# A change to a kernel

A Trainium2 kernel in raw Bass. Each change is traced through the code before it is run; then its result is given, and at the end why.

## The inputs

From the reference program:

~~~python
D_MODEL = 1024
BATCH = 1
SEQ = 256
DEPTH = 2
N_MIXERS = 2
N_ATTN_LAYERS = (DEPTH + 1) // 2
N_HGRN_LAYERS = DEPTH // 2
ATT_HEADS = 16
ATT_HEAD_DIM = 64
ATT_KV_HEADS = 2
Q_LORA_RANK = 256
IDX_HEADS = 8
IDX_DIM = 128
INDEX_TOPK = 256
Q_BLOCK = 128
ATT_KV_DIM = ATT_KV_HEADS * ATT_HEAD_DIM
ATT_IN_DIM = Q_LORA_RANK + 2 * ATT_KV_DIM + IDX_DIM + IDX_HEADS
HGRN_EXPAND = 128
HGRN_HEADS = D_MODEL // HGRN_EXPAND
HGRN_F_DIM = HGRN_HEADS * HGRN_EXPAND
HGRN_V_DIM = D_MODEL // HGRN_HEADS
HGRN_CHUNK = 64
HGRN_IN_DIM = 2 * HGRN_F_DIM + D_MODEL + D_MODEL
D_FF = -(-8 * D_MODEL // (3 * 256)) * 256
ROPE_THETA = 500000.0
ATT_ROT_DIM = ATT_HEAD_DIM // 4
IDX_ROT_DIM = IDX_DIM // 4
DEEPNORM_ALPHA = (2 * DEPTH) ** 0.25
DEEPNORM_BETA = (8 * DEPTH) ** -0.25
LN_EPS = 1e-5
RMS_EPS = 1e-6
DEPTH_2 = 1
N_HEADS = 16
HEAD_DIM = D_MODEL // N_HEADS
D_FF_2 = ((8 * D_MODEL // 3 + 255) // 256) * 256
CONV_WIDTH = 3
MOBA_BLOCK = 256
MOBA_TOPK = 3
MOBA_QCHUNK = 32
def setup_inputs(seed=0):
    out = dict(first_inputs(seed))
    for name, value in second_inputs(seed + 1).items():
        if name != "x":
            out[name + "_2"] = value
    return out
def setup_inputs(seed=0):
    import zlib
    import numpy as np
    out = dict(_drawn_inputs(seed))
    spreads = {}
    factors = {'att_g_cq': 8.0,
     'att_g_ik': 8.0,
     'att_b_ik': 8.0,
     'hgrn_lb_logits': 4.135,
     'hgrn_g_norm': 8.0,
     'attn_norm_2': 7.371,
     'ffn_norm_2': 3.898,
     'conv_b_2': 3.909,
     'final_norm_2': 2.871}
    for name, (base, spread) in spreads.items():
        noise = np.random.default_rng([zlib.crc32(name.encode()), seed]).standard_normal(out[name].shape)
        drawn = base * np.exp(spread * noise) if base else spread * noise
        out[name] = __import__('jax').numpy.asarray(drawn.astype(out[name].dtype))
    for name, factor in factors.items():
        out[name] = (out[name] * factor).astype(out[name].dtype)
    return out
~~~

## The kernel

This version passes the check below. Parts that the changes do not touch are left out, as marked.

~~~python
from contextlib import ExitStack
import numpy as np
import concourse.bass as bass
from concourse import mybir
F32 = mybir.dt.float32
F32R = mybir.dt.float32r
I32 = mybir.dt.int32
U8 = mybir.dt.uint8
ALU = mybir.AluOpType
ACT = mybir.ActivationFunctionType
AXX = mybir.AxisListType.X
P = 128
T = 256
RT = T // P
D = 1024
KT = D // P
HALF = D // 2
# ... lines 18 to 32 left out
HH, DH = 8, 128
CHUNK = 64
PAIRS = 8
OUT_AFTER = (2, 4, 6, 7)
LEVELS = 7
MASKED = 4
# ... lines 39 to 58 left out
def weight_units(w):
# ... lines 60 to 62 left out
    def down(m, tiles):
        v = m.rearrange("(t p) n -> p t n", p=P)
        return [[(0, 2, D, v[:, 2 * j:2 * j + 2, :])] for j in range(tiles // 2)]
    w_in = w["att_w_in"]
    a = up(w_in, 0)
# ... lines 68 to 74 stand in the diff
    for c in (0, 2, 4, 1, 3, 5):
        m += up(w["w_qkv_2"], 512 * c)
    m += down(w["w_o_2"], 8)
    return a, h, m
N_A, N_H, N_M, N_F = 9, 20, 16, 3 * NFF
U_IN, U_IQ, U_UQ, U_AO = 0, 3, 4, 5
U_F0 = N_A
U_H = U_F0 + N_F
U_HO = U_H + 16
U_F1 = U_H + N_H
U_M = U_F1 + N_F
# ... lines 86 to 88 left out
class Chain:
    def __init__(self, eng, sem):
        self.eng, self.sem, self.n = eng, sem, 0
# ... lines 92 to 95 left out
    def __call__(self, ins):
        self.eng.wait_ge(self.sem, self.mark(ins))
def build(nc, w, out):
    ctx = ExitStack()
    with ctx:
        def sb(name, shape, dt=F32):
            return ctx.enter_context(nc.sbuf_tensor(name, shape, dt))
        sems = {}
        def S(name):
            if name not in sems:
                sems[name] = ctx.enter_context(nc.semaphore(name))
            return sems[name]
# ... lines 108 to 112 left out
        h = sb("h", [P, RT, D])
# ... lines 114 to 117 left out
        gvec = sb("gvec", [P, D])
# ... lines 119 to 125 left out
        work = sb("work", [P, 24500])
# ... lines 127 to 129 left out
        def flat(ap):
            return ap.rearrange("p a b -> p (a b)")
# ... lines 132 to 142 left out
        PG = ctx.enter_context(nc.psum_tensor("PG", [P, 2, 512], F32))
        PA = ctx.enter_context(nc.psum_tensor("PA", [P, 4, 512], F32))
        TB = ctx.enter_context(nc.psum_tensor("TB", [P, 2, 512], F32))
# ... lines 146 to 192 left out
        vi = carve(RT, D)
        sg = carve(RT, D)
        fT = carve(HH, T)
        kTh = carve(HH, T)
        qTh = carve(HH, T)
        qd = carve(HH, T)
        decay = [fT]
# ... lines 200 to 203 left out
        oh = qh
        sqh = flat(qd).rearrange("p (a b) -> p a b", a=RT)
        ssq = carve(16)
        gno = carve(DH)
# ... lines 208 to 229 left out
        ev = {}
        n = 0
        turned_p, turned_o = {"": [], "2": []}, {"": [], "2": []}
        for name, k in (("x", 4), ("c0", 2), ("cq", 1), ("ki", 2), ("qi", 4), ("q", 4), ("heads", ""),
                        ("n1", 4), ("f0", 2 * NFF), ("n2", 4), ("hf", 4), ("hk", 4), ("hq", 4), ("ho", 4), ("n3", 4),
                        ("f1", 2 * NFF), ("y1", 4), ("q2a", 2), ("k2a", 2), ("heads", "2"),
                        ("y2", 4), ("f2", 2 * NFF)):
            if name == "heads":
                for p in range(PAIRS):
                    turned_p[k] += [n, n + 1]
                    n += 2
                    if p == 2 and k:
                        ev["q2b"], ev["k2b"] = n, n + 2
# ... lines 243 to 247 left out
            ev[name] = n
            n += k
        def bc(row, n_):
            return bass.AP(row.tensor, row.offset, [[0, n_]] + [list(x) for x in row.ap])
# ... lines 252 to 261 left out
        def freed(eng, e):
            eng.wait_ge(bank_free(e), e // 2 + 1)
        def quarter(q):
            return slice(q * UNIT // 4, (q + 1) * UNIT // 4)
        def rope(eng, link, x, heads, half, c0):
            n_ = heads * half
            cos = trig[:, :, 0, c0:c0 + half].unsqueeze(2).broadcast_to([P, RT, heads, half])
            sin = trig[:, :, 1, c0:c0 + half].unsqueeze(2).broadcast_to([P, RT, heads, half])
            x1, x2 = x[:, :, :, 0:half], x[:, :, :, half:2 * half]
            r = [t[:, :, 0:n_].rearrange("p r (g c) -> p r g c", g=heads) for t in (rt1, rt2, rt3, rt4)]
            eng.tensor_tensor(r[0], x1, cos, ALU.mult)
            eng.tensor_tensor(r[1], x2, sin, ALU.mult)
            eng.tensor_tensor(r[2], x2, cos, ALU.mult)
# ... lines 275 to 285 stand in the diff
                if u >= RING:
                    sp.wait_ge(S("w_used"), u - RING + 1)
            def load(u):
                slot_free(u)
                for o, t, c, view in units[u]:
# ... lines 291 to 297 left out
            def load_down(slot, i, down):
                dst = raw[:, slot, :].rearrange("p (t c) -> p t c", t=2)
                v = down.rearrange("(g t p) n -> p g t n", p=P, t=2)[:, bass.ds(i, 1), :, :]
                sp.dma_start(dst, v.rearrange("p g t n -> p (g t) n")).then_inc(S(f"w_loaded{slot}"), 16)
            def ffn(U, gate, val, down):
# ... lines 303 to 305 left out
                for i in range(1, NFF):
# ... lines 307 to 312 left out
                    load_down(u % RING, i - 1, down)
                slot_free(U + N_F - 1)
                load_down((U + N_F - 1) % RING, NFF - 1, down)
            hv = w["x"].rearrange("(r p) n -> p r n", p=P)
            sp.dma_start(h[:, 0, :], hv[:, 0, :]).then_inc(S("x_loaded0"), 16)
            for u in range(2):
                _, tiles, cols, view = units[u][0]
                for g, landed_ in enumerate((f"first_loaded{u}", f"w_loaded{u}")):
                    dst = raw[:, u, g * UNIT // 2:(g + 1) * UNIT // 2].rearrange("p (t c) -> p t c", c=cols)
# ... lines 322 to 328 left out
            ffn(U_F1, *w["ffn1"])
# ... lines 330 to 338 left out
        def _(pool):
# ... lines 340 to 381 left out
            pool.dma_start(rel_dram, relv[0:HQ, :].unsqueeze(1).broadcast_to([HQ, P, REL_W]))\
# ... lines 383 to 389 left out
            for f in range(2):
                pool.wait_ge(S("q_a"), f + 1)
                q_half = qr[:, :, f * HALF:(f + 1) * HALF].rearrange("p r (g c) -> p r g c", g=HQ // 2)
# ... lines 393 to 409 left out
            pool.dma_start(gno, bc(w["hgrn_g_norm"], P)).then_inc(S("lb_loaded"), 16)
# ... lines 411 to 413 left out
            hf = flat(qd)[:, 0:P]
            for n_ in range(MASKED):
                m = 1 << n_
# ... lines 417 to 419 left out
                v3 = hf.rearrange("p (b q) -> p b q", q=2 * m)
                link(pool.affine_select(out=v3, in_=v3, compare_op=ALU.is_ge, fill=0.0, base=0,
                                        pattern=[[-2 * m, nb], [0, 2 * m]], channel_multiplier=1))
                link(pool.affine_select(out=v3, in_=v3, compare_op=ALU.is_ge, fill=0.0, base=m - 1,
                                        pattern=[[2 * m, nb], [0, 2 * m]], channel_multiplier=-1))
# ... lines 425 to 432 stand in the diff
                power(C_LN[2][r])
            load_gb(3)
            pool.dma_start(gatt, bc(w["attn_norm_2"], P)).then_inc(S("gatt"), 16)
            for k in C_YLN + C_YRMS:
                power(k)
# ... lines 438 to 446 left out
            def gate_value(i):
                freed(pool, ev["f2"] + 2 * i + 1)
# ... lines 449 to 456 left out
        for u in range(U_ALL + RING):
            two = any(U <= u < U + N_F and (u - U < 2 or ((u - U) % 3 != 1 and u != U + N_F - 1))
                      for U in (U_F0, U_F1, U_F2))
# ... lines 460 to 463 left out
        def hi(u):
            if u >= U_ALL:
                return
            s, g = u % RING, u % HRING
            nc.scalar.wait_ge(S(f"w_loaded{s}"), landed[u])
            if u >= HRING:
                nc.scalar.wait_ge(S("w_used"), u - HRING + 1)
            n_ = unit_len(u)
            nc.scalar.activation(whi[:, g, 0:n_], raw[:, s, 0:n_], ACT.Copy).then_inc(S("w_hi"), 1)
        def lo(u):
            if u >= U_ALL:
                return
            s, g = u % RING, u % HRING
            n_ = unit_len(u)
            nc.vector.wait_ge(S("w_hi"), u + 1)
            nc.vector.tensor_tensor(wlo[:, s, 0:n_], raw[:, s, 0:n_], whi[:, g, 0:n_].bitcast(F32),
                                    ALU.subtract).then_inc(S("w_lo"), 1)
        def hi_quarter(u, q):
# ... lines 482 to 485 left out
            ins = nc.scalar.activation(whi[:, g, quarter(q)], raw[:, s, quarter(q)], ACT.Copy)
# ... lines 487 to 495 left out
        @block.scalar
        def _(act):
            ac = nc.scalar
            link = Chain(act, S("act_chain"))
            def turned(e):
# ... lines 501 to 508 stand in the diff
                      .then_inc(S("x_hi"), 1)
            def x_hi_rows(name, r):
                for g in range(2):
                    e = ev[name] + 2 * r + g
                    turned(e)
                    ac.activation(xhi[:, 4 * g:4 * g + 4, r * P:(r + 1) * P],
                                  TB[:, e % 2, :].rearrange("p (k c) -> p k c", k=4), ACT.Copy)\
                      .then_inc(S("x_hi"), 1)
            squared = [0]
            def row_squares(r, ready):
                for f in range(2):
# ... lines 520 to 523 left out
                    ac.activation(squares[:, f, :], h[:, r, f * HALF:(f + 1) * HALF], ACT.Square,
                                  accum_out=ve[:, 8 + 2 * r + f:9 + 2 * r + f]).then_inc(S("h_sq"), 1)
            def copy_turned(name, dst, tiles=range(0, KT, 2)):
                for j, k in enumerate(tiles):
                    e = ev[name] + (k // 2 if name in ("hf", "hk") else j)
                    turned(e)
                    ac.activation(flat(dst[:, k:k + 2, :]), TB[:, e % 2, :], ACT.Copy)\
                      .then_inc(bank_free(e), 1)
            def out_hi(tag, g):
                e = turned_o[tag][g]
                turned(e)
                ac.activation(flat(xhi[:, 2 * g:2 * g + 2, :]), TB[:, e % 2, :], ACT.Copy).then_inc(S("x_hi"), 1)
            def attention(tag, probs_made):
                def probs(hd):
                    act.wait_ge(S("amin" + tag), 2 * hd + 2)
                    for r, (a, b) in enumerate(((0, 128), (128, 384))):
                        ac.activation(pr[:, hd % 4, a:b], pr[:, hd % 4, a:b], ACT.Exp, scale=-1.0,
# ... lines 541 to 544 left out
                for p in range(PAIRS):
# ... lines 546 to 550 left out
                    ac.activation(pT[:, hd % 4, :], TB[:, e % 2, 0:384], ACT.Copy).then_inc(S("odd_turned" + tag), 1)
# ... lines 552 to 554 left out
            def ffn(k, U, name):
                T0 = ev[name]
                def f_hi(i):
                    for f in range(2):
                        act.wait_ge(S("t_full"), i * 2 + (T0 + f + 1))
                        ac.activation(fhi[:, f, :], TB[:, (T0 + f) % 2, 0:T], ACT.Copy).then_inc(S("x_hi"), 1)
                def gates(i, u):
# ... lines 562 to 565 left out
                    ac.activation(fe, sums[:, 0:2, 0:FC], ACT.Sigmoid).then_inc(S("gate"), 1)
                def gate_row(r):
                    ac.activation(fe[:, r, :], PG[:, r, 0:FC], ACT.Sigmoid).then_inc(S("gate" if r else "gate_rows"), 1)
                def f_hi_row(r):
                    e = T0 + 2 * (NFF - 1) + r
                    turned(e)
                    ac.activation(xhi[:, 0:2, r * P:(r + 1) * P], TB[:, e % 2, 0:T].rearrange("p (f c) -> p f c", f=2),
                                  ACT.Copy).then_inc(S("x_hi"), 1)
# ... lines 574 to 599 left out
            for u in range(2):
                act.wait_ge(S(f"first_loaded{u}"), 16)
                ac.activation(whi[:, u, first], raw[:, u, first], ACT.Copy).then_inc(S("first_hi"), 1)
                act.wait_ge(S(f"w_loaded{u}"), landed[u])
                ac.activation(whi[:, u, second], raw[:, u, second], ACT.Copy).then_inc(S("w_hi"), 1)
# ... lines 605 to 610 left out
            ac.activation(pin[:, :, 0:512], PG[:, :, :], ACT.Copy).then_inc(S("pin"), 1)
# ... lines 612 to 618 left out
            ac.activation(flat(xhi[:, 0:2, :]), TB[:, ev["cq"] % 2, :], ACT.Copy).then_inc(S("x_hi"), 1)
            hi(5)
            full(U_IQ)
            ac.activation(qi[:, 0, :], flat(PA[:, 0:2, :]), ACT.Copy).then_inc(S("qi_a"), 1)
            e = ev["ki"]
            turned(e)
            ac.activation(flat(kT), TB[:, e % 2, :], ACT.Copy).then_inc(bank_free(e), 1)
            turned(e + 1)
            ac.activation(kiT, TB[:, (e + 1) % 2, 0:T], ACT.Copy).then_inc(bank_free(e + 1), 1)
            copy_turned("qi", qiT)
            hi(6)
            for hd in range(HI):
# ... lines 631 to 633 left out
                ac.activation(relu[:, hd % 2, :], PA[:, hd % 4, 0:384], ACT.Relu).then_inc(S("relu"), 1)
# ... lines 635 to 663 left out
            ac.activation(lb, lb1, ACT.Sigmoid, scale=-1.0).then_inc(S("lb_sig"), 1)
            def gate(dst, j, ps, what):
                ac.activation(dst[:, :, j * HALF:(j + 1) * HALF], ps, ACT.Sigmoid).then_inc(S(what), 1)
            hi(U_H + 3)
            full(U_H + 1)
            gate(kr, 0, PG[:, :, :], "f_sig")
# ... lines 670 to 672 left out
            gate(kr, 1, PA[:, 0:2, :], "f_sig")
# ... lines 674 to 676 left out
            gate(qh, 0, PA[:, 2:4, :], "q_sig")
            hi(U_H + 8)
            copy_turned("hf", fT, (0, 2))
            hi(U_H + 9)
            full(U_H + 7)
            gate(qh, 1, PG[:, :, :], "q_sig")
            copy_turned("hf", fT, (4, 6))
            hi(U_H + 10)
            copy_turned("hk", kTh, (0, 2))
            hi(U_H + 11)
            copy_turned("hk", kTh, (4, 6))
            full(U_H + 9)
            ac.activation(vi[:, :, 0:HALF], PA[:, 0:2, :], ACT.Copy).then_inc(S("vi"), 1)
            hi(U_H + 12)
            copy_turned("hq", qTh)
            hi(U_H + 13)
            def take(i):
                m = 1 << i
                for b in range(4):
                    act.wait_ge(S("lv_full"), 4 * i + b + 1)
                    for o in range(0, P, 2 * m):
                        src = PA[o:o + m, b, 0:4 * CHUNK].rearrange("p (g c) -> p g c", g=4)[:, :, o // 2:o // 2 + m]
                        last = ac.activation(aT[o:o + m, 0:2, 2 * b:2 * b + 2, o + m:o + 2 * m]
                                             , src.rearrange("p (r c) m -> p r c m", r=2), ACT.Copy)
# ... lines 701 to 726 stand in the diff
            x_hi_rows("n3", 1)
            ffn(1, U_F1, "f1")
            hi(U_M + 2)
            normed = lambda r, f: act.wait_ge(S("norm"), 4 * 3 + 2 * r + f + 1)
            row_squares(0, normed)
# ... lines 732 to 735 left out
            def qkv_rows(c):
                full(U_M + 2 * c + 1)
                for r in range(RT):
                    dst = dsts[c % 3][:, r, (c // 3) * HALF:(c // 3 + 1) * HALF]
                    scale = rstd[:, r:r + 1] if c % 3 else ve[:, 4 + r:5 + r]
                    last = ac.activation(dst, PA[:, 2 * (c % 2) + r, :], ACT.Copy, scale=scale)
# ... lines 742 to 796 left out
            def conv_first(i):
# ... lines 798 to 800 left out
                for s in range(2):
                    act.wait_ge(S("t_full"), i * 2 + (T0 + s + 1))
                    for f in range(2):
                        ac.activation(cv[:, 2 * s + f, :], TB[:, (T0 + s) % 2, f * T:(f + 1) * T], ACT.Identity,
                                      scale=cwi[:, 2, s, f:f + 1], bias=cwi[:, 3, s, f:f + 1])\
                          .then_inc(S("conv0"), 1)
            def conv_gate(i):
                freed(act, T0 + 2 * i + 1)
                ac.activation(ce, cv[:, 0:2, :], ACT.Sigmoid).then_inc(S("cgate"), 1)
            def conv_hi(i):
# ... lines 811 to 814 left out
                ac.activation(dst[:, 0:2, :], fhT, ACT.Copy).then_inc(S("c_hi"), 1)
# ... lines 816 to 836 left out
        def _(vec):
# ... lines 838 to 841 left out
            def full(u):
                vec.wait_ge(S("w_used"), u + 1)
            nxhi = [0]
            def lo_of_bank(dst, e, src_hi):
                nxhi[0] += 1
# ... lines 847 to 854 stand in the diff
                    nxhi[0] += 1
                    vec.wait_ge(S("x_hi"), nxhi[0])
                    parts = (z[:, 4 * g:4 * g + 4, r * P:(r + 1) * P] for z in (xlo, xhi))
                    dst, src_hi = parts
                    e = ev[name] + 2 * r + g
                    bank = TB[:, e % 2, :].rearrange("p (k c) -> p k c", k=4)
                    ve_.tensor_tensor(dst, bank, src_hi.bitcast(F32), ALU.subtract).then_inc(bank_free(e), 1)
            def out_lo(tag, g):
                lo_of_bank(flat(xlo[:, 2 * g:2 * g + 2, :]), turned_o[tag][g], flat(xhi[:, 2 * g:2 * g + 2, :]))
            def attention(tag, bias, first_minima):
                def minima(hd):
                    vec.wait_ge(S("logit" + tag), hd // 2 + 1)
                    for r, (a, b) in enumerate(((0, 128), (128, 384))):
                        ve_.tensor_tensor_reduce(pr[:, hd % 4, a:b], PG[:, hd % 2, a:b], bias(hd, r), 1.0, 3e38,
                                                 ALU.add, ALU.min, amin[:, hd, r:r + 1])\
                           .then_inc(S("amin" + tag), 1)
                def turn_out(hd):
                    e = turned_p[tag][hd]
                    turned(e)
                    ve_.tensor_copy(pT[:, hd % 4, :], TB[:, e % 2, 0:384]).then_inc(S("even_turned" + tag), 1)
                def reciprocals(p):
                    heads = slice(2 * p, 2 * p + 2)
                    vec.wait_ge(S("prob" + tag), 4 * p + 4)
                    return link.mark(ve_.reciprocal(arec[:, heads, :], asum[:, heads, :]))
                def output(hd):
                    e = turned_p[tag][hd]
                    vec.wait_ge(S("pv" + tag), hd + 1)
                    ve_.tensor_tensor(orow[:, :, HD * hd:HD * hd + HD],
                                      TB[:, e % 2, 384:512].rearrange("p (r c) -> p r c", r=RT),
                                      arec[:, hd, :].unsqueeze(2).broadcast_to([P, RT, HD]), ALU.mult)\
# ... lines 885 to 980 left out
            def ffn(k, U, name):
                T0 = ev[name]
                x0 = nxhi[0]
                def f_lo(i):
                    for f in range(2):
                        vec.wait_ge(S("x_hi"), i * 2 + (x0 + f + 1))
# ... lines 987 to 1001 left out
                def f_lo_row(r):
                    e = T0 + 2 * (NFF - 1) + r
                    rows = slice(r * P, (r + 1) * P)
                    vec.wait_ge(S("x_hi"), x0 + 2 * NFF - 1 + r)
# ... lines 1006 to 1058 left out
            ve_.tensor_copy(relT[0:BUCKETS, :], TB[0:BUCKETS, e % 2, 0:HQ]).then_inc(bank_free(e), 1)
# ... lines 1060 to 1073 left out
            ve_.tensor_scalar(relv[0:HQ, 0:T], PA[0:HQ, 2, 0:T], -1.0, None, ALU.mult).then_inc(S("relv"), 1)
# ... lines 1075 to 1101 left out
            ve_.tensor_copy(qi[:, 1, :], flat(PA[:, 2:4, :])).then_inc(S("qi_b"), 1)
# ... lines 1103 to 1120 left out
            n_ = 0
            for k in range(TOPK // 8):
                src = score if k == 0 else left
                for find in (True, False):
                    for r, (a, b) in enumerate(((0, 128), (128, 384))):
                        if n_ >= 2:
                            vec.wait_ge(S("topk"), n_ - 1)
# ... lines 1128 to 1132 left out
                        n_ += 1
            vec.wait_ge(S("topk"), n_)
# ... lines 1135 to 1139 left out
            lo(U_F0 + 1)
            add_and_layer_norm(U_AO + 3, 0, "n1")
            lo(U_F0 + 2)
            second_rows = ffn(0, U_F0, "f0")
            add_and_layer_norm(U_F0 + N_F - 1, 1, "n2", second_rows)
            lo(U_H + 2)
            vec.wait_ge(S("lb_sig"), 1)
            link(ve_.tensor_scalar(lb1, lb, -1.0, 1.0, ALU.mult, ALU.add))
            def forget(j):
                cols = slice(j * HALF, (j + 1) * HALF)
                v = kr[:, :, cols]
                lbb = lb[:, cols].unsqueeze(1).broadcast_to([P, RT, HALF])
                lb1b = lb1[:, cols].unsqueeze(1).broadcast_to([P, RT, HALF])
                vec.wait_ge(S("f_sig"), j + 1)
                link(ve_.tensor_tensor(v, v, lb1b, ALU.mult))
                link(ve_.tensor_tensor(lf[:, :, cols], v, lbb, ALU.add))
                ve_.tensor_scalar(v, lf[:, :, cols], -1.0, 1.0, ALU.mult, ALU.add).then_inc(S("kr"), 1)
            def silu(j, ps):
                v = qh[:, :, j * HALF:(j + 1) * HALF]
                vec.wait_ge(S("q_sig"), j + 1)
                ve_.tensor_tensor(v, v, ps, ALU.mult).then_inc(S("qh"), 1)
            lo(U_H + 3)
            forget(0)
            lo(U_H + 4)
            lo(U_H + 5)
            forget(1)
            lo(U_H + 6)
            lo(U_H + 7)
            silu(0, PA[:, 2:4, :])
            lo(U_H + 8)
            lo(U_H + 9)
# ... lines 1171 to 1186 stand in the diff
            def take(i):
                n_ = P if i == MASKED else P // 2
                for b in range(4):
                    if i == MASKED:
                        vec.wait_ge(S("diag_full"), b + 1)
                    else:
                        vec.wait_ge(S("lv_full"), 4 * i + b + 1)
                    for r in range(RT):
                        dst = aT[:, r, 2 * b:2 * b + 2, :]
                        src = PA[:, b, r * 2 * n_:(r + 1) * 2 * n_].rearrange("p (h c) -> p h c", h=2)
                        mk = maskt[:, i, :]
                        if i < MASKED:
                            m = 1 << i
                            dst = dst.rearrange("p h (b s m) -> p h b s m", s=2, m=m)[:, :, :, 1, :]
                            src = src.rearrange("p h (b m) -> p h b m", m=m)
                            mk = mk.rearrange("p (b s m) -> p b s m", s=2, m=m)[:, :, 1, :]
                        for c in range(2):
                            ins = ve_.copy_predicated(dst[:, c], mk, src[:, c])
                    ins.then_inc(S("lv_taken"), 1)
# ... lines 1206 to 1212 stand in the diff
            decayed(0)
            take(0)
            for i in range(2, 7):
                whole(i)
            lo(U_H + 14)
            decayed(1)
            take(1)
            lo(U_H + 15)
            decayed(2)
            take(2)
            lo(U_H + 16)
            decayed(3)
# ... lines 1225 to 1262 stand in the diff
            second_rows = ffn(1, U_F1, "f1")
            def last_layer_norm(r):
                ln_apply(3, r, C_YLN[r])
                vec.wait_ge(S("norm"), 4 * 3 + 2 * (r + 1))
            u = U_F1 + N_F - 1
# ... lines 1268 to 1287 left out
            for u in range(U_M + 2, U_M + 8):
                lo(u)
            vec.wait_ge(S("relb"), 16)
            attention("2", lambda hd, r: relb[:, hd, 128:256] if r == 0 else relb[:, hd, :],
                      lambda: lo(U_M + 8))
            vec.wait_ge(S("w_lo"), U_F2 + 1)
            lo(U_F2 + 1)
# ... lines 1295 to 1362 left out
        def _(pe):
# ... lines 1364 to 1367 left out
            def parts_ready(e):
                freed(pe, e)
            def turn_rows(name, rows, ready=None, events=range(4)):
                for g in events:
                    e = ev[name] + g
                    t_bank(e)
                    if ready:
                        ready(g)
                    for k in range(2):
                        for r in range(RT):
                            last = nc.tensor.transpose(TB[:, e % 2, (2 * k + r) * P:(2 * k + r + 1) * P],
                                                       rows[:, r, (2 * g + k) * P:(2 * g + k + 1) * P], ident[:, :])
                    last.then_inc(S("t_full"), 1)
# ... lines 1381 to 1423 left out
            def up_tiles(u, bank, ks):
                for k in ks:
                    s, t = k // 4, k % 4
                    if t == 0:
                        pe.wait_ge(S("w_lo"), u + s + 1)
                    for r in range(RT):
                        last = products(bank(r), k, r, u + s, slice(t * 512, (t + 1) * 512), k == 0, k == KT - 1)
                    if t == 3:
                        last.then_inc(S("w_used"), 1)
# ... lines 1433 to 1442 left out
            def down(u, k0, first, last_, xh=None, xl=None, between=None):
                pe.wait_ge(S("w_lo"), u + 1)
                def tile(t, r):
                    for f in range(2):
                        ins = products(PA[:, 2 * r + f, :], k0 + t, r, u,
                                       slice(t * D + f * 512, t * D + (f + 1) * 512),
                                       first and t == 0, last_ and t == 1, xh, xl)
                    return ins
                if between:
                    for r in range(RT):
                        for t in range(2):
                            last = tile(t, r)
                        if r == 0:
                            between()
                else:
                    for t in range(2):
                        for r in range(RT):
                            last = tile(t, r)
                last.then_inc(S("w_used"), 1)
            def closing(*units, between=None):
                for r in range(RT):
                    for n_, (u, k0, xh, xl, ready) in enumerate(units):
                        final = n_ == len(units) - 1
                        ready(r)
                        if r == 0:
                            pe.wait_ge(S("w_lo"), u + 1)
                        for f in range(2):
                            for t in range(2):
                                last = products(PA[:, 2 * r + f, :], k0 + t, r, u,
                                                slice(t * D + f * 512, t * D + (f + 1) * 512), False,
                                                final and t == 1, xh, xl)
                            if final:
                                last.then_inc(S("w_used" if r and f else "rows_part"), 1)
                            elif between and r == 0 and f == 0:
                                between()
                        if r and not final:
                            last.then_inc(S("w_used"), 1)
# ... lines 1480 to 1499 left out
            def attention(tag, keys, value, first_logits, turned_first, outputs_made, late=()):
                def logits(p):
                    if p:
                        pe.wait_ge(S("amin" + tag), 4 * p)
                    if p == PAIRS // 2:
                        parts_ready(ev["k2b" if tag else "q"] + (1 if tag else 3))
                    for r, (a, n_) in enumerate(((0, 128), (128, 256))):
                        for c in range(2):
                            rows = slice(HD * c, HD * c + HD)
                            last = mm(PG[:, c, a:a + n_], qT[rows, p, r * P:(r + 1) * P], keys(p)[rows, 0:n_],
                                      start=True, stop=True)
                    last.then_inc(S("logit" + tag), 1)
                def turn(hd):
# ... lines 1513 to 1515 left out
                    for c in range(3):
                        last = nc.tensor.transpose(TB[:, e % 2, c * P:(c + 1) * P],
                                                   pr[:, hd % 4, c * P:(c + 1) * P], ident[:, :])
                    last.then_inc(S("t_full"), 1)
                def pv(hd):
                    e = turned_p[tag][hd]
                    pe.wait_ge(S(("odd_turned" if hd % 2 else "even_turned") + tag), hd // 2 + 1)
                    o = TB[:, e % 2, 384:512]
# ... lines 1524 to 1539 left out
                    if p in late:
                        logits(p + 2)
                    if p in OUT_AFTER[:3]:
                        turn_out_rows(tag, OUT_AFTER.index(p))
            def out_closing(U, tag):
# ... lines 1545 to 1556 stand in the diff
                def step(i):
                    turn(i - 1)
                    up(U + 3 * i - 1, bank)
                    hidden_ready(i - 1)
                    down(U + 3 * i + 1, 0, False, False, fhi, flo)
                up(U + 2, bank, lambda: turn(0), tiles)
                hidden_ready(0)
                down(U + 4, 0, True, False, fhi, flo)
# ... lines 1565 to 1567 left out
                if turn_last is None:
                    up(U + 3 * NFF - 4, bank)
                    hidden_ready(NFF - 2)
                    down(U + 3 * NFF - 2, 0, False, False, fhi, flo, between=lambda: turn(NFF - 1))
                    hidden_ready(NFF - 1)
                    closing((U + N_F - 1, 0, None, None, lambda r: None))
                    return
                u = U + 3 * NFF - 4
                for r in range(RT):
                    for k in range(KT):
# ... lines 1578 to 1582 left out
                        last = products(bank(r), k, r, u + s, slice(t * 512, (t + 1) * 512), k == 0, k == KT - 1)
# ... lines 1584 to 1588 left out
                closing((U + N_F - 2, 0, fhi, flo, lambda r: turn_last(1) if r else None),
                        (U + N_F - 1, 0, None, None, last_ready))
            def swiglu(k, U, name, x_name, ready):
                T0 = ev[name]
                def turn(i):
                    pe.wait_ge(S("hidden"), i + (k * NFF + 1))
                    for f in range(2):
                        t_bank(T0 + 2 * i + f)
                        for r in range(RT):
                            last = nc.tensor.transpose(TB[:, (T0 + f) % 2, r * P:(r + 1) * P],
# ... lines 1599 to 1614 left out
            turn_and_up(U_IN, lambda r: PG[:, r, :], "x", h, lambda r, g: pe.wait_ge(S(f"x_loaded{r}"), 16))
# ... lines 1616 to 1618 left out
            nc.tensor.transpose(TB[0:BUCKETS, e % 2, 0:HQ], relrow[0:HQ, :], ident[0:HQ, 0:HQ]).then_inc(S("t_full"), 1)
# ... lines 1620 to 1629 left out
            mm(PA[0:HQ, 2, 0:T], relT[0:BUCKETS, :], hot[0:BUCKETS, :], start=True, stop=True).then_inc(S("reldist"), 1)
# ... lines 1631 to 1656 left out
            for hd in range(HI):
# ... lines 1658 to 1660 left out
                mm(PA[:, hd % 4, 128:384], qiT[:, hd, P:T], kiT, start=True, stop=True).then_inc(S("iscore"), 1)
# ... lines 1662 to 1669 left out
            turn_rows("q", qr, lambda g: pe.wait_ge(S("q_r"), 1), range(2))
            parts_ready(ev["q"] + 1)
            def first_logits():
                turn_rows("q", qr, lambda g: pe.wait_ge(S("q_r"), 2), range(2, 4))
                keep_warm(WARM)
            def keep_warm(n_):
                for _ in range(n_):
                    mm(PA[:, 0, :], xhi[:, 4, 0:P], flat(xhi[:, 4:6, :]), start=True, stop=True)
# ... lines 1678 to 1692 left out
            turn_and_up(U_H, lambda r: PG[:, r, :], "n2", h, lambda r, g: pe.wait_ge(S("norm"), 4 + 2 * r + g + 1))
            up(U_H + 2, lambda r: PA[:, r, :])
            up(U_H + 4, lambda r: PA[:, 2 + r, :])
            gate_bank, turn_bank, low = lambda r: PG[:, r, :], lambda r: TB[:, r, :], lambda r: PA[:, r, :]
            pe.wait_ge(S("f_sig"), 1)
            up_tiles(U_H + 6, gate_bank, range(4))
            pe.wait_ge(S("kr"), 1)
            turn_tiles("hf", lf, (0, 2))
            up_tiles(U_H + 6, gate_bank, range(4, 8))
# ... lines 1702 to 1704 left out
            up_tiles(U_H + 8, low, range(3))
            turn_tiles("hk", kr, (0, 2))
            up_tiles(U_H + 8, low, range(3, 6))
            turn_tiles("hk", kr, (4, 6))
            up_tiles(U_H + 8, low, range(6, 8))
            pe.wait_ge(S("qh"), 2)
            turn_rows("hq", qh)
            up_tiles(U_H + 10, gate_bank, range(2))
            parts_ready(ev["hq"] + 3)
            pe.wait_ge(S("vi"), 1)
            pe.wait_ge(S("hconst"), 1)
            for b in range(4):
                for r in range(RT):
                    for c in range(2):
                        rows = slice(r * P, (r + 1) * P)
                        last = mm(PA[:, b, (2 * r + c) * P:(2 * r + c + 1) * P],
# ... lines 1721 to 1728 stand in the diff
                        pe.wait_ge(S("lv_copied"), 4 * (i - MASKED - 1) + b + 1)
                    for r in range(RT):
                        for c in range(2):
                            rows = slice(r * P, (r + 1) * P)
                            late = qd[:, 2 * b + c, rows].rearrange("p (b s m) -> p b s m", s=2, m=1 << i)[:, :, 1, :]
                            o = (2 * r + c) * CHUNK
                            last = mm(PA[:, b, o:o + CHUNK], kTh[:, 2 * b + c, rows], late, start=True, stop=True)
                    last.then_inc(S("lv_full"), 1)
            up_tiles(U_H + 10, gate_bank, range(2, 5))
            level(0)
            up_tiles(U_H + 10, gate_bank, range(5, 8))
            level(1)
            up_tiles(U_H + 12, turn_bank, range(3))
            level(2)
# ... lines 1743 to 1776 stand in the diff
            up(U_M + 2, upper)
            pe.wait_ge(S("qkv"), 1)
            up_tiles(U_M + 4, lower, range(4))
            turn_tiles("q2a", q2, (0, 2))
            up_tiles(U_M + 4, lower, range(4, 6))
            pe.wait_ge(S("qkv"), 2)
            turn_tiles("k2a", k2, (0, 2))
            up_tiles(U_M + 4, lower, range(6, 8))
            parts_ready(ev["k2a"] + 1)
            def turned_first(p):
                if p == 0:
                    up_tiles(U_M + 6, upper, range(4, 8))
                if p == 1:
                    up_tiles(U_M + 8, lower, range(4, 8))
                if p == 2:
                    up_tiles(U_M + 10, upper, range(2, 3))
                if p == 3:
                    up_tiles(U_M + 10, upper, range(6, 8))
# ... lines 1795 to 1804 left out
            def outputs_made(p):
                if p == 0:
                    pe.wait_ge(S("qkv"), 3)
                    up_tiles(U_M + 8, lower, range(4))
                if p == 1:
                    pe.wait_ge(S("qkv"), 4)
                    up_tiles(U_M + 10, upper, range(2))
                if p == 2:
                    up_tiles(U_M + 10, upper, range(3, 4))
                    turn_tiles("q2b", q2, (4, 6))
                    up_tiles(U_M + 10, upper, range(4, 5))
                    pe.wait_ge(S("qkv"), 5)
                    turn_tiles("k2b", k2, (4, 6))
                    up_tiles(U_M + 10, upper, range(5, 6))
# ... lines 1819 to 1865 left out
~~~

## The check

Each version is built for the chip and then run in the instruction-level simulator with its race detector on. The run must end, and the outputs must be finite and agree with the reference within bounds. A version can fail by a data race, a semaphore race, a deadlock, NaN or inf, wrong values, a read of memory that it has not written, or a refusal by the build. The simulator fills memory that was never written with NaN and refuses most reads of bytes that still belong to an earlier tile.

## Change 1, to the kernel above

~~~diff
--- before.py
+++ after.py
@@ -68,7 +68,7 @@
     a.append([(0, 8, IN_COLS - 512, w_in.rearrange("(t p) n -> p t n", p=P)[:, :, 512:IN_COLS])])
     a += down(w["att_w_iq"], 2) + down(w["att_w_uq"], 2) + down(w["att_w_o"], 8)
     h = []
-    for c in (2, 3, 0, 1, 4, 5, 6, 7):
+    for c in (2, 3, 0, 1, 4, 6, 7, 5):
         h += up(w["hgrn_w_in"], 512 * c)
     h += down(w["hgrn_w_o"], 8)
     m = []
@@ -275,11 +275,6 @@
             link(eng.tensor_tensor(r[3], x1, sin, ALU.mult))
             eng.tensor_tensor(x1, r[0], r[1], ALU.subtract)
             return eng.tensor_tensor(x2, r[2], r[3], ALU.add)
-        def out_gates(eng, link, r):
-            g = sg[:, r, :]
-            link(eng.tensor_tensor(g, g, flat(fT)[:, r * D:(r + 1) * D], ALU.mult))
-            gv = g.rearrange("p (g c) -> p g c", c=DH)
-            return eng.tensor_tensor(gv, gv, gno.unsqueeze(1).broadcast_to([P, HH, DH]), ALU.mult)
         @block.sync
         def _(sp):
             def slot_free(u):
@@ -425,8 +420,6 @@
                 link(pool.tensor_copy(maskt[:, n_, :], hf))
             link(pool.tensor_copy(maskt[:, MASKED, :], ident[:, :]))
             pool.memset(aT[:, 0:2, :, :], 0.0).then_inc(S("hconst"), 1)
-            pool.wait_ge(S("g_sig"), 1)
-            out_gates(pool, link, 0).then_inc(S("sg"), 1)
             for b in range(4):
                 power(C_HEADS + b)
             for r in range(RT):
@@ -501,8 +494,8 @@
                 act.wait_ge(S("t_full"), e + 1)
             def full(u):
                 act.wait_ge(S("w_used"), u + 1)
-            def x_hi(name, k=4):
-                for g in range(k):
+            def x_hi(name, parts=range(4)):
+                for g in parts:
                     e = ev[name] + g
                     turned(e)
                     ac.activation(flat(xhi[:, 2 * g:2 * g + 2, :]), TB[:, e % 2, :], ACT.Copy)\
@@ -701,26 +694,32 @@
                     last.then_inc(S("lv_copied"), 1)
             hi(U_H + 14)
             full(U_H + 11)
-            ac.activation(vi[:, :, HALF:D], PG[:, :, :], ACT.Copy).then_inc(S("vi"), 1)
+            ac.activation(sg[:, :, 0:HALF], PG[:, :, :], ACT.Copy).then_inc(S("g_raw"), 1)
             hi(U_H + 15)
             hi(U_H + 16)
             full(U_H + 13)
-            ac.activation(sg[:, :, 0:HALF], TB[:, :, :], ACT.Copy).then_inc(S("g_raw"), 1)
+            ac.activation(sg[:, :, HALF:D], TB[:, :, :], ACT.Copy).then_inc(S("g_raw"), 1)
+            act.wait_ge(S("g_raw"), 2)
+            ac.activation(flat(fT), flat(sg), ACT.Sigmoid).then_inc(S("g_sig"), 1)
+            take(4)
             hi(U_H + 17)
-            take(4)
-            hi(U_H + 18)
             take(5)
             take(6)
+            def squares_of(b, bank):
+                act.wait_ge(S("ho"), b + 1)
+                ac.activation(flat(sqh)[:, b * 512:(b + 1) * 512], bank, ACT.Square).then_inc(S("ho_sq"), 1)
+            for b in range(2):
+                squares_of(b, PA[:, b, :])
+            hi(U_H + 18)
             full(U_H + 15)
-            ac.activation(sg[:, :, HALF:D], PG[:, :, :], ACT.Copy).then_inc(S("g_raw"), 1)
-            act.wait_ge(S("g_raw"), 2)
-            ac.activation(flat(fT), flat(sg), ACT.Sigmoid).then_inc(S("g_sig"), 1)
-            for b in range(4):
-                act.wait_ge(S("ho"), b + 1)
-                ac.activation(flat(sqh)[:, b * 512:(b + 1) * 512], PA[:, b, :], ACT.Square)\
-                  .then_inc(S("ho_sq"), 1)
-            x_hi("ho")
-            for u in range(U_HO + 3, U_F1 + 2):
+            ac.activation(vi[:, :, HALF:D], PG[:, :, :], ACT.Copy).then_inc(S("vi"), 1)
+            x_hi("ho", (0,))
+            for b in range(2):
+                squares_of(2 + b, PG[:, b, :])
+            x_hi("ho", (1,))
+            hi(U_HO + 3)
+            x_hi("ho", (2, 3))
+            for u in range(U_HO + 4, U_F1 + 2):
                 hi(u)
             hi(U_F1 + 2)
             x_hi_rows("n3", 0)
@@ -847,8 +846,8 @@
                 vec.wait_ge(S("x_hi"), nxhi[0])
                 ve_.tensor_tensor(dst, TB[:, e % 2, 0:dst.shape[1]], src_hi.bitcast(F32), ALU.subtract)\
                    .then_inc(bank_free(e), 1)
-            def x_lo(name, k=4):
-                for g in range(k):
+            def x_lo(name, parts=range(4)):
+                for g in parts:
                     lo_of_bank(flat(xlo[:, 2 * g:2 * g + 2, :]), ev[name] + g, flat(xhi[:, 2 * g:2 * g + 2, :]))
             def x_lo_rows(name, r):
                 for g in range(2):
@@ -1171,16 +1170,21 @@
             silu(1, PG[:, :, :])
             lo(U_H + 10)
             lo(U_H + 11)
-            def pairs(z, i):
-                return flat(z).rearrange("p (b s m) -> p b s m", s=2, m=1 << i)
-            def spread(i, s, a=0, b=None):
-                d = flat(decay[i]).rearrange("p (b s) -> p b s", s=2)[:, a:b, s:s + 1]
+            def spread(i, s, part):
+                d = half(decay[i], part).rearrange("p (b s) -> p b s", s=2)[:, :, s:s + 1]
                 return d.broadcast_to([P, d.shape[1], 1 << i])
+            def half(z, part):
+                z = flat(z)
+                n_ = z.shape[1] // 2
+                return z[:, part * n_:(part + 1) * n_]
+            def pairs(z, i, part):
+                return half(z, part).rearrange("p (b s m) -> p b s m", s=2, m=1 << i)
             def decayed(i):
-                vec.wait_ge(S("lv_full"), 4 * (i + 1))
-                q_, k_ = pairs(qd, i)[:, :, 1, :], pairs(kTh, i)[:, :, 0, :]
-                ve_.tensor_tensor(q_, q_, spread(i, 0), ALU.mult)
-                ve_.tensor_tensor(k_, k_, spread(i, 1), ALU.mult).then_inc(S("lv_x"), 1)
+                for part in range(2):
+                    vec.wait_ge(S("lv_full"), 4 * i + 2 * part + 2)
+                    q_, k_ = pairs(qd, i, part)[:, :, 1, :], pairs(kTh, i, part)[:, :, 0, :]
+                    ve_.tensor_tensor(q_, q_, spread(i, 0, part), ALU.mult)
+                    ve_.tensor_tensor(k_, k_, spread(i, 1, part), ALU.mult).then_inc(S("lv_x"), 1)
             def whole(i):
                 d = flat(decay[i - 1]).rearrange("p (b s) -> p b s", s=2)
                 link(ve_.tensor_tensor(flat(decay[i]), d[:, :, 0], d[:, :, 1], ALU.mult))
@@ -1206,7 +1210,8 @@
             lo(U_H + 12)
             vec.wait_ge(S("hconst"), 1)
             freed(vec, ev["hq"] + 3)
-            ve_.tensor_tensor(flat(qd), flat(qTh), flat(fT), ALU.mult).then_inc(S("lv_x"), 1)
+            for part in range(2):
+                ve_.tensor_tensor(half(qd, part), half(qTh, part), half(fT, part), ALU.mult).then_inc(S("lv_x"), 1)
             take(MASKED)
             lo(U_H + 13)
             whole(1)
@@ -1225,38 +1230,53 @@
             take(3)
             lo(U_H + 17)
             decayed(4)
+            vec.wait_ge(S("g_sig"), 1)
+            link(ve_.tensor_tensor(flat(sg), flat(sg), flat(fT), ALU.mult))
             decayed(5)
-            vec.wait_ge(S("lv_full"), 4 * LEVELS)
-            q_ = qd[:, :, 3 * CHUNK:T]
-            ve_.tensor_tensor(q_, q_, decay[6][:, :, 2:3].broadcast_to([P, HH, CHUNK]), ALU.mult)
-            k_ = kTh[:, :, 0:CHUNK]
-            ve_.tensor_tensor(k_, k_, decay[6][:, :, 1:2].broadcast_to([P, HH, CHUNK]), ALU.mult)\
-               .then_inc(S("lv_x"), 1)
+            gv = flat(sg).rearrange("p (g c) -> p g c", c=DH)
+            link(ve_.tensor_tensor(gv, gv, gno.unsqueeze(1).broadcast_to([P, RT * HH, DH]), ALU.mult))
+            for part in range(2):
+                vec.wait_ge(S("lv_full"), 4 * (LEVELS - 1) + 2 * part + 2)
+                hs = slice(4 * part, 4 * part + 4)
+                q_ = qd[:, hs, 3 * CHUNK:T]
+                ve_.tensor_tensor(q_, q_, decay[6][:, hs, 2:3].broadcast_to([P, 4, CHUNK]), ALU.mult)
+                k_ = kTh[:, hs, 0:CHUNK]
+                ve_.tensor_tensor(k_, k_, decay[6][:, hs, 1:2].broadcast_to([P, 4, CHUNK]), ALU.mult)\
+                   .then_inc(S("lv_x"), 1)
             for b in range(2):
                 vec.wait_ge(S("lv_cross"), b + 1)
                 ve_.tensor_copy(flat(aT[:, 2, 4 * b:4 * b + 4, :]), TB[:, b, :]).then_inc(S("aT2"), 1)
-            vec.wait_ge(S("g_sig"), 1)
-            link(out_gates(ve_, link, 1))
-            for b in range(4):
+            def mean_squares(b):
                 vec.wait_ge(S("ho_sq"), b + 1)
                 link(ve_.tensor_reduce(ssq[:, 4 * b:4 * b + 4],
                                        flat(sqh)[:, b * 512:(b + 1) * 512].rearrange("p (g c) -> p g c", g=4),
                                        AXX, ALU.add))
                 ve_.tensor_scalar(ve[:, 4 * b:4 * b + 4], ssq[:, 4 * b:4 * b + 4], 1.0 / DH, RMS_EPS,
                                   ALU.mult, ALU.add).then_inc(S("ve"), 1)
-            vec.wait_ge(S("sg"), 1)
-            for b in range(4):
+            def gated(b, bank):
                 vec.wait_ge(S("rstd"), C_HEADS + b + 1)
                 for r in range(RT):
                     for c in range(2):
                         hd, g = 2 * b + c, 4 * b + 2 * r + c
                         cols = slice(hd * DH, (hd + 1) * DH)
                         ins = ve_.scalar_tensor_tensor(
-                            out=oh[:, r, cols], in0=PA[:, b, (2 * r + c) * P:(2 * r + c + 1) * P],
+                            out=oh[:, r, cols], in0=bank[:, (2 * r + c) * P:(2 * r + c + 1) * P],
                             scalar=rstd[:, g:g + 1], in1=sg[:, r, cols], op0=ALU.mult, op1=ALU.mult)
                 ins.then_inc(S("oh"), 1)
-            x_lo("ho")
-            for u in range(U_HO + 2, U_F1 + 2):
+            mean_squares(0)
+            mean_squares(1)
+            gated(0, PA[:, 0, :])
+            gated(1, PA[:, 1, :])
+            x_lo("ho", (0,))
+            lo(U_HO + 2)
+            mean_squares(2)
+            mean_squares(3)
+            x_lo("ho", (1,))
+            gated(2, PG[:, 0, :])
+            gated(3, PG[:, 1, :])
+            lo(U_HO + 3)
+            x_lo("ho", (2, 3))
+            for u in range(U_HO + 4, U_F1 + 2):
                 lo(u)
             add_and_layer_norm(U_HO + 3, 2, "n3")
             lo(U_F1 + 2)
@@ -1545,12 +1565,6 @@
                 closing((U + 2, 4, None, None, lambda r: parts_ready(turned_o[tag][2])),
                         (U + 3, 6, None, None, lambda r: parts_ready(turned_o[tag][3])),
                         between=lambda: turn_out_rows(tag, 3))
-            def out_proj(U, name):
-                for j in range(2):
-                    parts_ready(ev[name] + j)
-                    down(U + j, 2 * j, j == 0, False)
-                closing((U + 2, 4, None, None, lambda r: parts_ready(ev[name] + 2)),
-                        (U + 3, 6, None, None, lambda r: parts_ready(ev[name] + 3)))
             def ffn(U, x_name, rows, ready, turn, hidden_ready, tiles, turn_last=None, last_ready=None):
                 bank = lambda r: PG[:, r, :]
                 turn_and_up(U, lambda r: PA[:, r, :], x_name, rows, ready)
@@ -1721,8 +1735,8 @@
                                   kTh[:, 2 * b + c, rows], qTh[:, 2 * b + c, rows], start=True, stop=True)
                 last.then_inc(S("diag_full"), 1)
             def level(i):
-                pe.wait_ge(S("lv_x"), i + 1)
                 for b in range(4):
+                    pe.wait_ge(S("lv_x"), 2 * i + b // 2 + 1)
                     if i <= MASKED:
                         pe.wait_ge(S("lv_taken"), 4 * i + b + 1)
                     else:
@@ -1743,34 +1757,47 @@
             up_tiles(U_H + 12, turn_bank, range(3, 6))
             level(3)
             up_tiles(U_H + 12, turn_bank, range(6, 8))
-            pe.wait_ge(S("vi"), 2)
+            level(4)
+            pe.wait_ge(S("g_raw"), 1)
             up_tiles(U_H + 14, gate_bank, range(1))
-            level(4)
-            up_tiles(U_H + 14, gate_bank, range(1, 4))
             level(5)
-            up_tiles(U_H + 14, gate_bank, range(4, 6))
+            up_tiles(U_H + 14, gate_bank, range(1, 2))
             level(6)
-            up_tiles(U_H + 14, gate_bank, range(6, 8))
-            pe.wait_ge(S("lv_x"), LEVELS + 1)
-            pe.wait_ge(S("g_raw"), 1)
+            up_tiles(U_H + 14, gate_bank, range(2, 3))
+            pe.wait_ge(S("g_raw"), 2)
             for b in range(2):
+                pe.wait_ge(S("lv_x"), 2 * LEVELS + b + 1)
                 for c in range(4):
                     last = mm(TB[:, b, c * P:(c + 1) * P], kTh[:, 4 * b + c, 0:P], qd[:, 4 * b + c, P:T],
                               start=True, stop=True)
                 last.then_inc(S("lv_cross"), 1)
-            for b in range(4):
-                pe.wait_ge(S("lv_copied"), 4 * (LEVELS - MASKED))
-                pe.wait_ge(S("aT2"), 2)
+            up_tiles(U_H + 14, gate_bank, range(3, 4))
+            def outputs(b, bank):
+                pe.wait_ge(S("lv_copied"), 4 * (LEVELS - MASKED - 2) + b + 1)
                 for c in range(2):
                     hd = 2 * b + c
                     cols = slice(hd * DH, (hd + 1) * DH)
-                    o0, o1 = (PA[:, b, (2 * r + c) * P:(2 * r + c + 1) * P] for r in range(RT))
+                    o0, o1 = (bank[:, (2 * r + c) * P:(2 * r + c + 1) * P] for r in range(RT))
                     mm(o0, aT[:, 0, hd, :], vi[:, 0, cols], start=True, stop=True)
                     mm(o1, aT[:, 2, hd, :], vi[:, 0, cols], start=True, stop=False)
                     last = mm(o1, aT[:, 1, hd, :], vi[:, 1, cols], start=False, stop=True)
                 last.then_inc(S("ho"), 1)
-            turn_rows("ho", oh, lambda g: pe.wait_ge(S("oh"), g + 1))
-            out_proj(U_HO, "ho")
+            pe.wait_ge(S("aT2"), 1)
+            for b in range(2):
+                outputs(b, PA[:, b, :])
+            up_tiles(U_H + 14, gate_bank, range(4, 8))
+            pe.wait_ge(S("aT2"), 2)
+            turn_rows("ho", oh, lambda g: pe.wait_ge(S("oh"), g + 1), (0,))
+            pe.wait_ge(S("vi"), 2)
+            for b in range(2):
+                outputs(2 + b, PG[:, b, :])
+            turn_rows("ho", oh, lambda g: pe.wait_ge(S("oh"), g + 1), (1,))
+            for j in range(2):
+                parts_ready(ev["ho"] + j)
+                down(U_HO + j, 2 * j, j == 0, False)
+            turn_rows("ho", oh, lambda g: pe.wait_ge(S("oh"), g + 1), (2, 3))
+            closing((U_HO + 2, 4, None, None, lambda r: parts_ready(ev["ho"] + 2)),
+                    (U_HO + 3, 6, None, None, lambda r: parts_ready(ev["ho"] + 3)))
             swiglu(1, U_F1, "f1", "n3", lambda r, g: pe.wait_ge(S("norm"), 4 * 2 + 2 * r + g + 1))
             lower, upper = lambda r: PA[:, r, :], lambda r: PA[:, 2 + r, :]
             turn_and_up(U_M, lower, "y1", orow, lambda r, g: pe.wait_ge(S("y1_rows"), 2 * r + g + 1))
~~~

### Trace

1. The hunks in order.
- `weight_units`: the column blocks of `hgrn_w_in` become (2,3,0,1,4,6,7,5), so U_H+10 is g first half, U_H+12 g second half, U_H+14 v second half.
- `out_gates` and the pool's share of it go, with semaphore `sg`.
- ACT/DVE `x_hi`/`x_lo` take a tuple of parts.
- ACT: PG goes to `sg[:, :, 0:HALF]`, TB to `sg[:, :, HALF:D]`, the sigmoid into `fT` moves before `take(4)`, squares are split over PA 0-1 and PG 0-1, and `vi` second half comes after U_H+15.
- DVE: `spread`, `pairs`, `decayed` work in two halves, and `lv_x` counts two per level; gating moves to DVE; `mean_squares` and `gated` are split.
- PE: `out_proj` goes, `level` waits `lv_x` per bank pair, `outputs(b, bank)` has a new `lv_copied` count, and turns and `down` are interleaved.

2. Do columns match destinations? U_H+8 is c=4, copied to `vi[:, :, 0:HALF]`. U_H+10 is c=6, to sg low. U_H+12 is c=7, to sg high. U_H+14 is c=5, to `vi[:, :, HALF:D]`. They match.

3. `lv_x` counts. The first products give 1, 2. `decayed(i)` part p gives 2i+3+p, so decayed(0) gives 3, 4 and decayed(5) gives 13, 14; the last loop gives 15, 16. `level(0)` waits 1, 1, 2, 2; level(3) waits 7, 7, 8, 8; level(6) waits 13, 13, 14, 14. The cross products wait `2 * LEVELS + b + 1`, which is 15, 16. Each wait names the half its bank's heads lie in: in `level` bank b holds heads 2b and 2b+1, in the cross products bank b holds heads 4b to 4b+3, and a half is four heads (flat 1024 of 2048). In `decayed`, `lv_full` ≥ 4i+2·part+2 means the matmuls of banks up to 2·part+1 of level i are done, so PE has read their `qd` and `kTh` operands. Bank pairs agree.

4. Does the early sigmoid overwrite `fT` while it is still decay[0]? ACT writes after `full(U_H + 13)`. PE raises that count only after level(3), which waited `lv_x` ≥ 8, the second part of decayed(2). The readers of fT on DVE (the qd product, `whole(1)`, `decayed(0)`) all come before that increment. The order holds.

5. Gating on DVE: `wait_ge(S("g_sig"), 1)`, then a linked product over 2048 columns, then a linked product by `gno` broadcast to [P, 16, 128]. Both sizes agree. `gno` is loaded by a DMA that increments `lb_loaded`; the line that waits for it is left out, and DVE already used `gno` after the same g_sig and lb_sig waits. No verdict rests on it. The `sg` wait that is gone belonged to the pool's row, which no longer exists.

6. PE banks. U_H+14 writes PG after `g_raw` ≥ 1, the copy of PG. The cross products write TB after `g_raw` ≥ 2, the copy of TB. Level(4) goes to PA and needs neither. Level(4) waits `lv_taken` 16+b+1: the diagonal take and takes 0..3 give 20. It closes.

7. `lv_copied`. ACT's `take(i)` increments once per bank, so take(4) gives 1..4, take(5) gives 5..8, take(6) gives 9..12. `level(i)` waits `4 * (i - MASKED - 1) + b + 1`: level(5) waits 1..4 and level(6) waits 5..8, each freeing the bank of the level before. What must `outputs` wait for? It writes `PA[:, b]` for b=0,1, which take(6) reads, and reads `aT[:, 0, hd]` and `aT[:, 1, hd]`, into which take(6) writes rows 0..63, columns 64..127. The count required is 9+b. The new line is `4 * (LEVELS - MASKED - 2) + b + 1` = 4·(7−4−2)+b+1 = 5+b. That is the count level(6) had already met; it covers take(5) only. The removed line waited 12.

8. Does another wait put take(6) before outputs(0)? Going back on PE from outputs(0):
- `aT2` ≥ 1 comes from DVE after `lv_cross`. DVE's last waits were `lv_full` 26 and 28 (PE's), `g_sig` (ACT, before take(4)), and lo(U_H+17), which needs `w_hi` from hi(U_H+17), issued before take(5).
- `lv_x` 15, 16 is the same DVE chain.
- `g_raw` 2 comes before take(4).
- `up_tiles(U_H + 14, ...)` for k=0..3 waits `w_lo` of U_H+14, whose hi comes before take(4).
- `w_used` is PE's own.

None reaches take(6), whose incoming gate is `lv_full` 25..28 and whose own increments are `lv_copied` 9..12. Nobody waits for those on this path. Vector and Scalar queues being FIFO within an engine does not help across engines.

So PE's matmul into PA bank 0 and ACT's read of PA bank 0 are unordered, and so are ACT's writes to aT and PE's stationary read. The Trainium skill's PSUM page states that a TensorE write and a ScalarE read of one bank and quadrant at once raise a collision, and that nothing arbitrates.

9. Could outputs(2) and (3) be exposed too? They wait 7 and 8, but write PG. Their aT heads come from take(6) banks 2 and 3. Before them PE waits `oh` ≥ 1, which depends on `rstd`, `ve` and `ho_sq`; ACT's squares are issued after take(6). ACT completes in queue order, so those are ordered. Only outputs(0) and outputs(1) are exposed.

10. Remaining cycles. ACT's `squares_of(0,1)` need `ho` 1, 2, issued by PE before k=4..7 of U_H+14. hi(U_H+18) comes next, then full(U_H+15), which PE reaches without ACT. PE's turn of part 0 needs `oh` 1: DVE has ho_sq 1, 2. `vi` 2 follows full(U_H+15). DVE's lo(U_HO+2) has hi(U_H+18). PE's down(U_HO+1) needs lo(U_H+17), done. closing needs lo(U_HO+2) and lo(U_HO+3), both issued before `x_lo("ho", (2, 3))`. No cycle shows. HRING is left out, but the old hi(U_H+18) came earlier against w_used than the new one.

11. `down(U_HO)` writes PA 0..3. PE has waited `oh` 2, so gated(0) and gated(1) are past, and take(6) of banks 2, 3 is past by step 9. sqh aliases qd; squares follow `ho`, later in PE order than the cross products that read qd. It holds.

12. Weighing. One fault stands: the `lv_copied` count in `outputs` is four short, leaving ACT's take(6) and PE's outputs(0), outputs(1) unordered on PA banks 0, 1 and on aT. In time the copies probably finish first, since the cross products and a DVE round trip lie between, so values might survive. The race detector goes by order, and should report this pair on any schedule. No deadlock or earlier fault was found. The forecast is a data race.

Verdict before the run: it fails with a data race (chance of passing: 5 in 100).

### Result

The version failed with a data race.

~~~text
RaceCondition: Single-core race (core 0)
READ(work) without proper synchronization with prior op WRITE(work) which is Activation instruction #225, but this READ is only synchronized with Activation instructions through #224.
Prior Instruction I-1124 : ACT Activation wait:S[lv_full]>=25 out=[dt.float32@work_set+20544:[[24500, 64], [1024, 2], [128, 2], [1, 64]]] in=[dt.float32@PA_set:[[2048, 64], [1, 256]], 0, 1, 0] func=ActivationFunctionType.Copy  update:S[lv_copied]++1
Current Instruction I-5696 :  PE Matmult wait:S[lv_copied]>=5 out=[dt.float32@PA_set:[[2048, 128], [1, 128]]] in=[dt.float32@work_set+8192:[[24500, 128], [1, 128]], dt.float32@work_set+20480:[[24500, 128], [1, 128]]] start_tensor_calc=True stop_tensor_calc=True tile_size=(128, 128) tile_position=(0, 0) 
~~~

## Trying a fix

Steps 7 and 8 found it. The writer, waiting `lv_full` >= 25, is bank 0 of ACT's `take(6)`; the reader, waiting `lv_copied` >= 5, is `outputs(0)` reading `aT[:, 0, 0, :]`. Work+20544 is 64 columns into the block read at 20480. The repair must supply 9+b.

~~~diff
--- before.py
+++ after.py
@@ -1774,5 +1774,5 @@
             up_tiles(U_H + 14, gate_bank, range(3, 4))
             def outputs(b, bank):
-                pe.wait_ge(S("lv_copied"), 4 * (LEVELS - MASKED - 2) + b + 1)
+                pe.wait_ge(S("lv_copied"), 4 * (LEVELS - MASKED - 1) + b + 1)
                 for c in range(2):
                     hd = 2 * b + c
~~~

The wait becomes 9 to 12 for b = 0 to 3, the increments of `take(6)` bank by bank, so both the `aT` writes and the reads of PA come first. ACT reaches `take(6)` without needing `ho`, and level(6) is already issued, so no cycle forms; the total of 12 is reachable. A slip hidden behind this race, perhaps in the left-out ring size HRING or in the reordered `ho` turns, is the remaining risk and looks small. Chance of passing: 93 in 100.

The patched version passed the check.

The pass confirms that the new count closes the race and that no later fault fails the check; the patched version was not run on a chip. It cures the fault: each `outputs(b)` waits for the bank of `take(6)` that it needs, not for all four as before the change. It gives up the unsound overlap of `outputs(0)` and `outputs(1)` with the bank of `take(6)` that each one uses; `outputs(0)` may still overlap the later banks. The printed lines show no other place to mend.

## Why change 1 failed

The deciding rule is in the message: a read needs synchronization with the prior write; the counts come from the code. A wait for at least a count orders only the increments up to that count. Before the change, every bank waited for `4 * (LEVELS - MASKED)` = 12, the end of the last pass. A chip is exposed too: the Trainium skill's overview calls unsynced concurrent access a real hazard.

The trace in hindsight. The forecast of a data race was right. Steps 7 and 8 decided it and hold: one gives the count, the other closes off the other routes. Step 8 put the PA bank 0 clash first and `aT` second; the message names only the `aT` pair, so the run does not show the bank clash by itself, and no version was run on a chip. Step 5 left the load of `gno` open because the waiting line is not printed, and step 10 rested on the unprinted `HRING`. The patched version keeps both arrangements unchanged, so its pass settles them for the simulator. Step 12's view that the copies probably finish first is a timing guess that no run tests. Step 9's finding that only `outputs(0)` and `outputs(1)` are exposed was not tested on its own, since the message stops at the first pair and the patch raises all four waits.

To carry over. When one wait on a counting semaphore is split into per-bank waits, list which increments each producer pass gives, and check that every new threshold reaches the increment of the last pass that still touches the consumer's bank or operand, not the one of the pass before it, unless another wait on the consumer's path already orders that pass.
